# A change to a kernel

A Trainium2 kernel in Tile. Each change is traced through the code before it is run; then its result is given, and at the end why.

## The inputs

From the reference program:

~~~python
D_MODEL = 2048
BATCH = 1
SEQ = 256
DEPTH = 2
N_MIXERS = 3
ROPE_THETA = 500000.0
ROPE_FRACTION = 4
Q_BLOCK = 128
NORM_EPS = 1e-6
ADA_CHUNKS = 6
FFN_HIDDEN = -(-8 * D_MODEL // (3 * 256)) * 256
DA_HEADS = D_MODEL // 128
DA_QK_DIM = 64
DA_V_DIM = 2 * DA_QK_DIM
DA_Q_COLS = DA_HEADS * 2 * DA_QK_DIM
DA_IN = 2 * DA_Q_COLS + DA_HEADS * DA_V_DIM
SSD_INNER = 2 * D_MODEL
SSD_HEAD_DIM = 64
SSD_HEADS = SSD_INNER // SSD_HEAD_DIM
SSD_GROUPS = 8
SSD_HPG = SSD_HEADS // SSD_GROUPS
SSD_STATE = 128
SSD_CONV = 4
SSD_CHUNK = 128
SSD_CONV_DIM = SSD_INNER + 2 * SSD_GROUPS * SSD_STATE
SSD_IN = SSD_INNER + SSD_CONV_DIM + SSD_HEADS
SA_HEADS = D_MODEL // 128
SA_KV_HEADS = 4
SA_HEAD_DIM = 128
SA_REP = SA_HEADS // SA_KV_HEADS
IDX_HEADS = 16
IDX_DIM = 64
TOPK_MAX = 256
SA_IN = SA_HEADS * SA_HEAD_DIM + 2 * SA_KV_HEADS * SA_HEAD_DIM + IDX_HEADS * IDX_DIM + IDX_DIM + IDX_HEADS
kernel_name = 'hybrid_diffattn_ssd_dsa_block'
~~~

The reference program's inputs, by name, type and shape:

~~~text
x: float32 [1, 256, 2048]
c: float32 [1, 2048]
positions: int32 [1, 256]
norm1_g: float32 [2, 2048]
norm2_g: float32 [2, 2048]
ada_w: float32 [2, 2048, 12288]
ada_b: float32 [2, 12288]
ffn_w_gate_up: float32 [2, 2048, 11264]
ffn_w_down: float32 [2, 5632, 2048]
da_w_in: float32 [1, 2048, 6144]
da_w_out: float32 [1, 2048, 2048]
da_q_norm_g: float32 [1, 64]
da_k_norm_g: float32 [1, 64]
da_lambda_q1: float32 [1, 64]
da_lambda_k1: float32 [1, 64]
da_lambda_q2: float32 [1, 64]
da_lambda_k2: float32 [1, 64]
da_subln_g: float32 [1, 128]
ssd_w_in: float32 [1, 2048, 10304]
ssd_conv_w: float32 [1, 4, 6144]
ssd_conv_b: float32 [1, 6144]
ssd_dt_bias: float32 [1, 64]
ssd_a_log: float32 [1, 64]
ssd_d_skip: float32 [1, 64]
ssd_norm_g: float32 [1, 4096]
ssd_w_out: float32 [1, 4096, 2048]
sa_w_in: float32 [0, 2048, 4176]
sa_w_out: float32 [0, 2048, 2048]
sa_q_norm_g: float32 [0, 128]
sa_k_norm_g: float32 [0, 128]
sa_idx_k_norm_g: float32 [0, 64]
~~~

## The kernel

This version passes the check below. Parts that the changes do not touch are left out, as marked.

~~~python
import math
from collections import deque
from contextlib import ExitStack
import concourse.bass as bass
import concourse.tile as tile
from concourse import mybir
from concourse.bass_isa import ReduceOp
from concourse.masks import make_identity
from concourse._compat import with_exitstack
F32 = mybir.dt.float32
F32R = mybir.dt.float32r
BF16 = mybir.dt.bfloat16
I32 = mybir.dt.int32
AF = mybir.ActivationFunctionType
ALU = mybir.AluOpType
AX = mybir.AxisListType
PSUM = bass.MemoryType.PSUM
D = 2048
T = 256
F = 5632
EPS = 1e-6
NEG = -1.0e30
INV_FREQ = [1.0, 0.1939227432012558, 0.03760603070259094, 0.007292664609849453,
            0.0014142135623842478, 0.00027424818836152554, 5.3182957344688475e-05,
            1.0313385246263351e-05]
LAMBDA_INIT = 0.8 - 0.6 * math.exp(-0.3 * 0)
RAW_BUFS = 7
W_BUFS = 4
RIPE = 1
PACE = 4
EPI = 3
ADA_UNITS = 140
PIECES = {
    "da_w_in": [(c, 512) for c in range(0, 6144, 512)],
    "da_w_out": [(c, 512) for c in range(0, 2048, 512)],
    "ffn_w_gate_up": [(c, 512) for c in range(0, 11264, 512)],
    "ffn_w_down": [(c, 512) for c in range(0, 2048, 512)],
    "ssd_w_in": [(c, 512) for c in range(0, 8704, 512)] + [(8704, 384), (9088, 384), (9472, 384), (9856, 448)],
    "ssd_w_out": [(c, 512) for c in range(0, 2048, 512)],
}
GRANULES = [(0, 256), (256, 256), (512, 512), (1024, 512), (1536, 512)]
LAG = 2
class Laid:
    def __init__(self, ap, name, rows, layer=0):
        self.ap, self.pieces = ap, PIECES[name]
        self.at, n = {}, 0
        for col, w in self.pieces:
            self.at[col] = n, w
            n += w
        self.width = n
        self.base = layer * rows * n
    def unit(self, row, col, n):
        at, w = self.at[col]
        assert w == n and row % 256 == 0
        return bass.AP(tensor=self.ap.tensor, offset=self.ap.offset + self.base + row * self.width + 256 * at,
                       ap=[[2 * n, 128], [1, 2 * n]])
def lay(w, name):
    import numpy as np
    parts = []
    for m in w:
        blocks = [m[:, c:c + n].reshape(-1, 2, 128, n).transpose(0, 2, 1, 3).reshape(m.shape[0] // 256, -1)
                  for c, n in PIECES[name]]
        parts.append(np.concatenate(blocks, axis=1).reshape(-1))
    return np.ascontiguousarray(np.concatenate(parts)[None, :])
def lay_mods(w):
    import numpy as np
    parts = []
    for v, kt, n in ((0, 4, 256), (1, 4, 256), (2, 8, 128)):
        for f in range(v * D, v * D + D, n):
            parts.append(w[:, f:f + n].reshape(16 // kt, kt, 128, n).transpose(0, 2, 1, 3).reshape(-1))
    return np.ascontiguousarray(np.concatenate(parts)[None, :])
def two_pi_parts():
    r = 2.0 * math.pi
    c1 = math.floor(r * 512.0) / 512.0
    r -= c1
    c2 = math.floor(r * 2.0 ** 21) / 2.0 ** 21
    r -= c2
    c3 = math.floor(r * 2.0 ** 33) / 2.0 ** 33
    return c1, c2, c3, r - c3
@with_exitstack
def block_kernel(ctx: ExitStack, tc: tile.TileContext, x, c, positions, norm1_g, norm2_g, ada_w, ada_b,
# ... lines 82 to 92 left out
        def __init__(self, engine, key, cost):
            self.engine, self.key, self.cost = engine, key, cost
        def __getattr__(self, name):
            fn = getattr(self.engine, name)
            def issue(dst, *a, **k):
                load[self.key] += self.cost(dst, a, k)
                return fn(dst, *a, **k)
            return issue
    def columns(ap):
        n = 1
        for d in ap.shape[1:]:
            n *= d
        return n
    pe = Metered(pe, "pe", lambda d, a, k: columns(d) * (0.42 if a and a[0].dtype == F32R else 0.84) + 3)
    dve = Metered(dve, "dve", lambda d, a, k: columns(d) * 1.04 + 65)
    const = ctx.enter_context(tc.tile_pool(name="const", bufs=1))
    rawp = ctx.enter_context(tc.tile_pool(name="rawp", bufs=RAW_BUFS))
    wp = ctx.enter_context(tc.tile_pool(name="wp", bufs=W_BUFS))
    actp = ctx.enter_context(tc.tile_pool(name="actp", bufs=4))
    rowp = ctx.enter_context(tc.tile_pool(name="rowp", bufs=1))
    t2 = ctx.enter_context(tc.tile_pool(name="t2", bufs=4))
    sm = ctx.enter_context(tc.tile_pool(name="sm", bufs=16))
    psum = ctx.enter_context(tc.tile_pool(name="psum", bufs=4, space=PSUM))
    ctx.enter_context(tc.manual_schedule())
    def bank(tag):
        return psum.tile([128, 512], F32, tag=tag, name=tag, bufs={"mm": 4, "wk": 3, "po": 1}[tag])
    def tmp(name="tmp"):
        return t2.tile([128, 512], F32, tag="t2", name=name)
    def small(n, name="sm"):
        return sm.tile([128, 8], F32, tag="sm", name=name)[:, :n]
    def small128(name):
        return t2.tile([128, 512], F32, tag="t2", name=name)[:, :128]
    def bcast(ap1, n):
        return bass.AP(tensor=ap1.tensor, offset=ap1.offset, ap=[[0, 128], [1, n]])
    fifo = deque()
    lagging = []
    waiting = {"u": 0}
# ... lines 130 to 134 left out
    def take(what, n=1):
        while free[what] < n:
            yield
        free[what] -= n
    def give(what, n=1):
        free[what] += n
    active = []
    pending = deque()
    def start(gen):
        if next(gen, StopIteration) is not StopIteration:
            active.append(gen)
        return gen
    gap = {"n": 0}
    hurry = []
    def step_all():
        for g in list(active):
            if next(g, StopIteration) is StopIteration:
                active.remove(g)
        gap["n"] -= 1
        if pending and gap["n"] <= 0 and pending[0][0]():
            _, g, n = pending.popleft()
            gap["n"] = n
            if next(g, StopIteration) is not StopIteration:
                active.append(g)
    def room():
        if not ada.get("metered"):
            return True
        if max(load["dve"] + 1200.0 * len(ripe), load["dma"]) > load["pe"] + ada["metered"]:
            return False
        return True
# ... lines 165 to 183 left out
    def flush_jobs(left=0):
        while len(jobs) > left:
            jobs.popleft()()
            while ripe:
                ripe.popleft()[1]()
        while ripe:
            ripe.popleft()[1]()
    def flush_steps():
        while active or pending:
            step_all()
    def step_until(gen):
        while gen in active:
            step_all()
    def pop():
        kind, fn = fifo.popleft()
        if kind == "c":
            fn()
            return
        if waiting["u"] <= 1:
            low_parts()
        done = fn()
        waiting[kind] -= 1 if done is None else done
        if kind == "u":
            tick()
    def flush():
        low_parts()
        while fifo:
            pop()
    def call(fn):
        fifo.append(("c", fn))
    def split_unit(w, row, col, n, p=wp):
        raw = rawp.tile([128, 2, 512], F32, tag="raw", name="raw")
        load["dma"] += 1270.0
        sp.dma_start(raw.rearrange("p a n -> p (a n)")[:, :2 * n], w.unit(row, col, n))
        raw = raw.rearrange("p a n -> p (a n)")[:, :2 * n].rearrange("p (a n) -> p a n", n=n)
        wh = p.tile([128, 2, 512], F32R, tag="wh", name="wh", bufs=W_BUFS)
        wl = p.tile([128, 2, 512], F32R, tag="wl", name="wl", bufs=W_BUFS)
        act.copy(wh[:, :, :n], raw)
        low_parts()
        lagging.append(lambda: dve.tensor_tensor(wl[:, :, :n], raw, wh[:, :, :n].bitcast(F32),
                                                 op=ALU.subtract))
        return wh, wl
    def low_parts():
        while lagging:
            lagging.pop(0)()
    def push_unit(w, row, col, n, mm):
        while waiting["u"] >= limit["u"]:
            pop()
        u = split_unit(w, row, col, n)
        waiting["u"] += 1
        fifo.append(("u", lambda: mm(u)))
    def load_raw(ap):
        raw = rawp.tile([128, 2, 512], F32, tag="raw", name="raw").rearrange("p a n -> p (a n)")
        sp.dma_start(raw, ap)
        return raw
    def push_raw(ap, fn):
        while len(stream) > 3:
            stream.popleft()[1]()
        raw = load_raw(ap)
        stream.append([LAG, lambda: fn(raw)])
    def products(ps, hl, half, w, n, first, last):
        h, l = hl
        wh, wl = w
        for a in range(2):
            k = 2 * half + a
            pe.matmul(ps[:, :n], h[:, k, :], wh[:, a, :n], start=first and a == 0, stop=False)
            pe.matmul(ps[:, :n], h[:, k, :], wl[:, a, :n], start=False, stop=False)
            pe.matmul(ps[:, :n], l[:, k, :], wh[:, a, :n], start=False, stop=last and a == 1)
    def feature_products(bk, hl, half, w, n, first, last):
        h, l = hl
        wh, wl = w
        for a in range(2):
            k = 2 * half + a
            for v, m in ((wh, h), (wh, l), (wl, h)):
                for f in range(n // 128):
                    o = (f % 2) * 256
                    pe.matmul(bk()[f // 2][:, o:o + 256], v[:, a, f * 128:(f + 1) * 128],
                              m[:, k, :], start=first and a == 0 and v is wh and m is h and f % 2 == 0,
                              stop=last and a == 1 and v is wl, skip_group_check=True)
    class Banks:
        def __init__(self, tags=("mm", "mm")):
            self.tags = tags
            self.b = None
        def __call__(self):
            if self.b is None:
                self.b = [bank(t) for t in self.tags]
            return self.b
    tail = []
    def push_features(bk, hq, w, row, col, n, first, last):
        def run(u, half):
            feature_products(bk, hq(), half, u, n, first and half == 0, last and half == 1)
        for half in range(2):
            push_unit(w, row + half * 256, col, n, lambda u, half=half: run(u, half))
    def push_k4(bk, hq, w, row, col, n, first, last, keep=False, between=None):
        def run(u, half):
            def block(b):
                products(bk()[b], hq()[b], half, u, n, first and half == 0, last and half == 1)
            if keep:
                tail.append(block)
                return 0
            for b in range(2):
                block(b)
                if hurry and b == 0:
                    step_all()
            return 1
# ... lines 289 to 294 left out
    def act_tiles():
        return (actp.tile([128, 4, 256], F32R, tag="ah", name="ah"),
                actp.tile([128, 4, 256], F32R, tag="al", name="al"))
    def blocks(hl):
        return [tuple(t[:, :, b * 128:(b + 1) * 128] for t in hl) for b in range(2)]
    def split_act(parts):
        h, l = act_tiles()
        for at, src in parts:
            act.copy(at(h), src)
            dve.tensor_tensor(at(l), src, at(h).bitcast(F32), op=ALU.subtract)
        return blocks((h, l))
    ident = const.tile([128, 128], F32, name="ident")
    make_identity(nc, ident)
    class Columns:
        def __init__(self, groups, st, queue):
            self.groups = groups
            self.st = st
            for i, (_, aps) in enumerate(groups):
                r = 0
                for a in aps:
                    queue.dma_start(self.st[r:r + a.shape[0], i, :], a)
                    r += a.shape[0]
        def finish(self, i):
            t = self.groups[i][0]
            n = t.shape[1]
            ps = bank("wk")
            pe.transpose(ps[:, :n], self.st[:n, i, :], ident[:n, :n])
            dve.tensor_copy(t, ps[:, :n])
    gcols = const.tile([128, 65], F32, name="gcols")
    bias_cols = [const.tile([128, 64], F32, name=f"bias{l}") for l in range(2)]
    bias_rows = ada_b.rearrange("l (v k p) -> l v k p", v=6, p=128)
    crows = rowp.tile([16, 128], F32, tag="acc", name="crows", bufs=2)
    sp.dma_start(crows, c.rearrange("o (k p) -> (o k) p", p=128))
    cols0 = Columns([
# ... lines 329 to 332 left out
                    actp.tile([128, 8, 128], F32, tag="ah", name="stage"), act)
    xt = [const.tile([128, D], F32, name=f"x_{b}") for b in range(2)]
    xq = [[xt[b][:, q * 512:(q + 1) * 512] for q in range(4)] for b in range(2)]
    ones = const.tile([128, 1], F32, name="ones")
    pool.memset(ones, 1.0)
    neghalf = const.tile([128, 16], F32, name="neghalf")
# ... lines 339 to 342 left out
    subc = const.tile([128, 1], F32, name="subc")
    def rstd_of(ss, n, count, name, out=None):
        v = small(n, name) if out is None else out
        pool.tensor_scalar(v, ss, 1.0 / count, EPS, op0=ALU.mult, op1=ALU.add)
        pool.tensor_tensor(v, v, neghalf[:, :n], op=ALU.pow)
        return v
    ssq = [[const.tile([128, 4], F32, name=f"ssq_{l}_{b}") for b in range(2)] for l in range(2)]
    def square_sum(src, dst):
        j = tmp("junk")
        act.activation(j, src, AF.Square, accum_out=dst)
    mods = {}
    def ada_job(layer, vec, finish, gate=False):
        st = {}
        last = 16 if gate else 15
        def unit(hf, k):
            def run():
                col = vec * D + hf * 1024
                raw = rawp.tile([128, 2, 512], F32, tag="raw", name="raw")
# ... lines 361 to 366 left out
                def use():
                    if k == 0:
                        st["acc"] = rowp.tile([128, 1024], F32, tag="acc", name="acc", bufs=2)
                        dve.tensor_scalar(st["acc"], rv, cT[:, 0:1], None, op0=ALU.mult)
                    else:
                        acc = st["acc"]
                        dve.scalar_tensor_tensor(acc, rv, 1.0 / 128.0 if k == 16 else cT[:, k:k + 1], acc,
                                                 op0=ALU.mult, op1=ALU.add)
                    if k == last:
                        acc = st["acc"]
                        ripe.append([1, lambda: finish(acc, hf)])
                ripe.append([RIPE, use])
# ... lines 379 to 383 left out
    def to_cols(acc, finish, hf):
        def steps():
            if ada.get("by_pool"):
                row = rowp.tile([128, D], F32, tag="gate", name="row")
# ... lines 388 to 390 left out
                pool.dma_start(sums[hf].rearrange("k p -> (k p)")[None, :], row[0:1, 0:1024])
                t = tmp("sums")[:8, :128]
                pool.dma_start(t, sums[hf])
                for _ in range(10):
                    yield
                yield from take("wk")
                ps = bank("wk")
                pe.transpose(ps[:, :8], t, ident[:8, :8])
                yield
                finish(ps[:, :8])
                give("wk")
                return
            yield from take("wk")
            ps = bank("wk")
            for k in range(8):
                pe.matmul(ps[:, k:k + 1], acc[:, k * 128:(k + 1) * 128], ones, start=True, stop=True)
# ... lines 407 to 410 left out
    def fin_shift(key, bias):
        t = mods["T", key] = const.tile([128, 16], F32, name=f"sh{key}")
        def f(acc, hf):
            sl = slice(8 * hf, 8 * hf + 8)
            to_cols(acc, lambda ps: dve.tensor_tensor(t[:, sl], ps, bias[:, sl], op=ALU.add), hf)
        return f
    def fin_scale(key, bias, g):
        t = mods["S", key] = const.tile([128, 16], F32, name=f"sc{key}")
        def f(acc, hf):
            sl = slice(8 * hf, 8 * hf + 8)
            def finish(ps):
                dve.tensor_tensor(t[:, sl], ps, bias[:, sl], op=ALU.add)
                dve.scalar_tensor_tensor(t[:, sl], t[:, sl], 1.0, g[:, sl], op0=ALU.add, op1=ALU.mult)
            to_cols(acc, finish, hf)
        return f
    def fin_gate(key):
        def f(acc, hf):
            if hf == 0:
                mods["G", key] = rowp.tile([128, D], F32, tag="gate", name="gate")
            for i in range(2):
                o = hf * 1024 + i * 512
                pool.partition_all_reduce(mods["G", key][:, o:o + 512], acc[:, i * 512:(i + 1) * 512], 128,
                                          ReduceOp.add)
        return f
    class Norm:
        def __init__(self, par, S, Tm):
            self.par, self.S, self.Tm = par, S, Tm
            self.ps, self.r = {}, {}
            self.h, self.whole = {}, {}
        def rstd(self, b):
            s = small(1, "ssum")
            dve.tensor_reduce(s, ssq[self.par][b], axis=AX.X, op=ALU.add)
            self.r[b] = rstd_of(s, 1, D, "rstd")
        def scaled(self, b, q, on_dve=False):
            xn = tmp("xn")
            if on_dve:
                dve.tensor_scalar(xn, xq[b][q], self.r[b], None, op0=ALU.mult)
            else:
                act.mul(xn, xq[b][q], self.r[b])
            return xn
        def transposes(self, b, q, xn, tag="wk"):
            ps = bank(tag)
            for i in range(4):
                pe.transpose(ps[:, i * 128:(i + 1) * 128], xn[:, i * 128:(i + 1) * 128], ident)
            self.ps[b, q] = ps
        def finish(self, b, q, on_act=False, later=False):
            ps = self.ps.pop((b, q))
            hm = tmp("hm")
            if q not in self.whole:
                self.whole[q] = act_tiles()
# ... lines 461 to 472 left out
            for a in range(2):
                k2 = slice(2 * a, 2 * a + 2)
                act.copy(h[:, k2, :], hm3[:, k2, :])
            def low():
                for a in range(2):
                    k2 = slice(2 * a, 2 * a + 2)
                    dve.tensor_tensor(l[:, k2, :], hm3[:, k2, :], h[:, k2, :].bitcast(F32), op=ALU.subtract)
# ... lines 480 to 482 left out
        def push_q(self, q, w, col, n, bk, features=False, between=None):
            if features:
                push_features(bk, lambda: self.whole[q], w, q * 512, col, n, q == 0, q == 3)
            else:
                push_k4(bk, lambda: self.h[q], w, q * 512, col, n, q == 0, q == 3, between=between)
        def push(self, w, col, n, bk, features=False, after=None):
            for q in range(4):
                self.push_q(q, w, col, n, bk, features)
                if after and q == 1:
                    call(after)
    def ahead_unit(end, i):
        w, col, n = end["next"]
        end.setdefault("xs", []).append(split_unit(w, i * 256, col, n, end["xp"]))
    def cross(end, norm, w, col, n, bk, leave):
        resid, xs = end["resid"], end["xs"]
        def first(b, q, halves=(0, 1)):
            for i in halves:
                products(bk()[b], norm.h[q][b], i, xs[2 * q + i], n, q == 0 and i == 0, False)
# ... lines 501 to 514 left out
        low = norm.finish(0, 1, True, True)
# ... lines 516 to 520 left out
        def scale():
            xn[0] = norm.scaled(1, 0, True)
            xn[1] = norm.scaled(1, 1)
# ... lines 524 to 531 left out
        low = norm.finish(1, 1, True, True)
# ... lines 533 to 550 left out
    def residual(ps, b, ch, gate, par, final=False):
        t = tmp("res")
        dve.tensor_tensor(t, ps, gate[:, ch * 512:(ch + 1) * 512], op=ALU.mult)
        dve.tensor_tensor(xq[b][ch], xq[b][ch], t, op=ALU.add)
        if final:
            q = sp if ch == 3 else pool
            q.dma_start(out[0, b * 128:(b + 1) * 128, ch * 512:(ch + 1) * 512], xq[b][ch])
        else:
            square_sum(xq[b][ch], ssq[par][b][:, ch:ch + 1])
    def residuals(bk, ch, key, par, final=False, blocks=(0, 1)):
        for b in blocks:
            residual(bk()[b], b, ch, mods["G", key], par, final)
    ph = ExitStack()
    dc = ph.enter_context(tc.tile_pool(name="dc", bufs=1))
    op_ = ph.enter_context(tc.tile_pool(name="op", bufs=8))
    pha = ExitStack()
    dp = pha.enter_context(tc.tile_pool(name="dp", bufs=1))
    for b in range(2):
        sp.dma_start(xt[b], x[0, b * 128:(b + 1) * 128, :])
    wide = rowp.tile([128, D], F32, tag="gate", name="junk")
    rx = []
    def row_scale(b):
        s = small(1, "ssum")
        act.activation(wide, xt[b], AF.Square, accum_out=s)
        rx.append(rstd_of(s, 1, D, "rstd"))
    row_scale(0)
    ps = bank("wk")
    pe.transpose(ps[:, :16], crows, ident[:16, :16])
    cT = const.tile([128, 16], F32, name="cT")
    act.activation(cT, ps[:, :16], AF.Silu)
    cT32 = dp.tile([128, 512], F32, name="cT32").rearrange("p (k m) -> p k m", m=32)
    dve.tensor_copy(cT32, cT[:, :, None].to_broadcast([128, 16, 32]))
    row_scale(1)
    c32m = dp.tile([128, 128], F32, name="c32m")
    pool.memset(c32m, 1.0 / 32.0)
    gate0 = mods["G", "m0"] = rowp.tile([128, D], F32, tag="gate", name="gate")
    posi = dc.tile([128, 2], I32, name="posi")
    pool.dma_start(posi, positions.rearrange("o (b t) -> t (o b)", t=128))
    gbs, gcol = {}, {}
    for nm, g in (("q", q_g), ("k", k_g)):
        gbs[nm] = dc.tile([128, 16], F32, name=f"gb{nm}")
        pool.dma_start(gbs[nm], bcast(g[0], 16))
        gcol[nm] = dc.tile([128, 1], F32, name=f"gc{nm}")
        for cc in range(2):
            pool.dma_start(gcol[nm][64 * cc:64 * cc + 64, :], g[0].rearrange("(d o) -> d o", o=1))
    lv = dp.tile([128, 512], F32, tag="on", name="lv", bufs=1)[:, :256].rearrange("p (i d) -> p i d", d=64)
    for i, v in enumerate((lq1, lk1, lq2, lk2)):
        pool.dma_start(lv[:, i, :], bcast(v[0], 64))
    ls = dc.tile([128, 2], F32, name="ls")
    def rotary_tables():
        posf = dc.tile([128, 2], F32, name="posf")
        dve.tensor_copy(posf, posi)
        ang = dc.tile([128, 2, 8], F32, name="ang")
# ... lines 604 to 611 left out
        for name, off in (("sin", 0.0), ("cos", 0.25)):
            t = dc.tile([128, 2, 8], F32, name=name)
            kk = dc.tile([128, 2, 8], F32, name=name + "k")
            kh = dc.tile([128, 2, 8], F32, name=name + "h")
# ... lines 616 to 641 left out
        for nm, sc in (("q", 0.125), ("k", 1.0)):
            gb, gc = gbs[nm], gcol[nm]
            A = dc.tile([128, 2, 16], F32, name=f"A{nm}")
            Bt = dc.tile([128, 2, 16], F32, name=f"B{nm}")
# ... lines 646 to 659 left out
    nlam = dc.tile([128, 1], F32, name="nlam")
    negm = []
    for qb in range(2):
        m = dc.tile([128, 512], BF16, name=f"negm{qb}")
# ... lines 664 to 669 left out
    identb = dc.tile([128, 128], BF16, name="identb")
    dve.tensor_copy(identb, ident)
    S0 = const.tile([128, 16], F32, name="S0")
    T0 = const.tile([128, 16], F32, name="T0")
    xT = [dp.tile([128, 4, 256], F32, tag=t, name=f"x{t}", bufs=2) for t in ("qT", "qT", "kT", "kT")]
    whole, hq = {}, {}
    def turn_x(q, b):
        xn = tmp("xn")
        dve.tensor_scalar(xn, xq[b][q], rx[b], None, op0=ALU.mult)
        ps = bank("wk")
        for i in range(4):
            pe.transpose(ps[:, i * 128:(i + 1) * 128], xn[:, i * 128:(i + 1) * 128], ident)
        act.copy(xT[q][:, :, b * 128:(b + 1) * 128], ps.rearrange("p (k t) -> p k t", k=4))
    def modulate(gi):
        f, n = GRANULES[gi]
        hms = []
        for k in range(f // 128, (f + n) // 128, 2):
            q, half = k // 4, k % 4 // 2
            if q not in whole:
                whole[q] = act_tiles()
                hq[q] = blocks(whole[q])
            hm = tmp("hm").rearrange("p (k t) -> p k t", k=2)
            hms.append((k // 2, whole[q], slice(2 * half, 2 * half + 2), hm))
            for i in range(2):
# ... lines 694 to 696 left out
        for _, (h, l), k2, hm in hms:
            act.copy(h[:, k2, :], hm)
        yield
        for at, (h, l), k2, hm in hms:
# ... lines 701 to 703 left out
    def item(vec, f, u):
        at = ((vec * 8 + f // 256) * 4 + u) * 131072
        return bass.AP(tensor=ada_m.tensor, offset=ada_m.offset + at, ap=[[1024, 128], [1, 1024]])
    def sums_of(vec, f, n, tag):
        st, items = {}, []
        def use(raw, sub, u):
            if sub == 0 and u == 0:
                st["ps"] = bank(tag)
            o = sub * 256
            for a in range(4):
                k = 4 * u + a
                pe.matmul(st["ps"][32 * a:32 * a + 32, o:o + 256], cT32[:, k, :], raw[:, a * 256:(a + 1) * 256],
                          start=(u == 0), stop=(u == 3), tile_position=(0, 32 * a), skip_group_check=True)
            if u == 3 and o + 256 == n:
                st["sb"] = tmp("adasb")
                act.copy(st["sb"][:, :n], st["ps"][:, :n])
        for sub in range(n // 256):
            for u in range(4):
                items.append((item(vec, f + 256 * sub, u), lambda raw, sub=sub, u=u: use(raw, sub, u)))
        return st, items
    def granule(gi):
        f, n = GRANULES[gi]
# ... lines 726 to 728 left out
        for vec in range(2):
            st, items = sums_of(vec, f, n, ("po", "wk")[vec])
            def finish(vec=vec, st=st):
                ps2 = bank("wk")
                for i in range(nk):
                    pe.matmul(ps2[:, i:i + 1], st["sb"][:, i * 128:(i + 1) * 128], c32m[:, 0:1], start=True, stop=True)
                t = S0 if vec else T0
                dve.tensor_tensor(t[:, sl], ps2[:, :nk], b_cols[0, vec][:, sl], op=ALU.add)
                if vec:
                    dve.scalar_tensor_tensor(t[:, sl], t[:, sl], 1.0, n1c[0][:, sl], op0=ALU.add, op1=ALU.mult)
                    active.append(modulate(gi))
# ... lines 740 to 742 left out
    def gate_load():
        c = gate["next"]
        if c < 16 and not gate["raws"]:
            gate["next"] += 1
            for u in range(2):
                at = (64 + 2 * c + u) * 131072
                gate["raws"].append(load_raw(bass.AP(tensor=ada_m.tensor, offset=ada_m.offset + at,
                                                     ap=[[1024, 128], [1, 1024]])))
    def gate_sum():
# ... lines 752 to 754 left out
        c = gate["next"] - 1
        ps = bank("mm")
        for u, raw in enumerate(raws):
            for a in range(8):
# ... lines 759 to 761 left out
        sb = small128("gsum")
        act.copy(sb, ps[:, 0:128])
        def steps():
            yield
            pe.matmul(ps[:, 128:256], c32m, sb, start=True, stop=True, skip_group_check=True)
            yield
            o = slice(c * 128, c * 128 + 128)
            dve.tensor_tensor(gate0[:, o], gate0[:, o], ps[:, 128:256], op=ALU.add)
# ... lines 770 to 775 left out
    def epilogue(nm, dst, n, src):
# ... lines 777 to 779 left out
        for b in range(2):
            sq = tmp("sq")
            act.activation(sq, src[b], AF.Square)
            sqs.append(sq)
# ... lines 784 to 798 left out
        for b in range(2):
            rt = dp.tile([128, 8, 16], F32, tag="rt", name="rt", bufs=2)
# ... lines 801 to 811 left out
        for b in range(2):
            yield from take("wk")
            ps = bank("wk")
            for h in range(4):
                pe.transpose(ps[:, h * 128:(h + 1) * 128], src[b][:, h * 128:(h + 1) * 128], ident)
            yield
            act.activation(dst[:, :, b * 128:(b + 1) * 128], ps.rearrange("p (h t) -> p h t", h=4),
# ... lines 819 to 822 left out
    def complete(n):
        hg, i = keys[n]
        if i == 2:
            ready[n] = part[n]
            return
        def steps():
            while hg >= 2 and begun[hg - 2] < 3:
                yield
            nm = "qk"[i]
            dst = dp.tile([128, 4, 256], F32, tag=f"{nm}T", name=f"{nm}T", bufs=2)
            yield from epilogue(nm, dst, n, part[n])
        start(steps())
# ... lines 835 to 838 left out
    def attend(hg, qb, heads):
# ... lines 840 to 842 left out
        yield from take("wk", 2)
        sc = [bank("wk"), bank("wk")]
        s3 = [t.rearrange("p (h k) -> p h k", k=nk) for t in sc]
        for cc in range(2):
# ... lines 847 to 885 left out
        yield from take("wk")
        ps = bank("wk")
        p3 = ps.rearrange("p (h k) -> p h k", h=nh)
        for i in range(nh):
            for kb in range(qb + 1):
                pe.transpose(p3[:, i, kb * 128:(kb + 1) * 128], e[0][:, i, kb * 128:(kb + 1) * 128], ident)
        yield
        a = e[0]
        act.copy(a, p3)
        give("wk")
        yield
# ... lines 897 to 899 left out
        if heads[0] == 0:
            yield from take("po")
            pos[hg, qb] = bank("po")
        while (hg, qb) not in pos:
            yield
# ... lines 905 to 914 left out
        yield
        sq = tmp("osq")
        ss = small(4, "oss")
        for h in range(4):
# ... lines 919 to 927 left out
        on = dp.tile([128, 512], F32, tag="on", name="on", bufs=1)
# ... lines 929 to 933 left out
        yield from take("wk")
        ps = bank("wk")
        for h in range(4):
            pe.transpose(ps[:, h * 128:(h + 1) * 128], on[:, h * 128:(h + 1) * 128], ident)
        give("on")
        yield
        ps3 = ps.rearrange("p (h t) -> p h t", h=4)
        oh = op_.tile([128, 4, 128], F32R, tag="oh", name="oh")
        ol = op_.tile([128, 4, 128], F32R, tag="ol", name="ol")
# ... lines 943 to 950 left out
    rq = [[dc.tile([128, 8], F32, name=f"rq{hg}_{b}") for b in range(2)] for hg in range(4)]
    hold = {}
    def put_aside(n, bk):
        hg, i = keys[n]
        fresh = n not in part
        if fresh:
            tag = ("oh", "ol", "v")[i]
            part[n] = [(dp if i == 2 else op_).tile([128, 4, 128], F32, tag=tag, name=f"part{tag}",
                                                    bufs=8).rearrange("p a n -> p (a n)") for b in range(2)]
        for b in range(2):
            if fresh:
                act.copy(part[n][b], bk[b])
            else:
                dve.tensor_tensor(part[n][b], part[n][b], bk[b], op=ALU.add)
# ... lines 965 to 969 left out
        def run(u):
            assert half in made_halves
            for b in range(2):
                products(bk()[b], hq[q][b], half % 2, u, 512, first, last)
                if hurry and b == 0:
                    step_all()
# ... lines 976 to 978 left out
    A, B = 6, 12
# ... lines 980 to 986 left out
    def stays(at):
        n, others = order[at][0], set()
        for m, _ in order[at + 1:]:
            if m == n:
                return len(others) < 2
            others.add(m)
        return False
# ... lines 994 to 1016 left out
    def ada_items(n):
        for _ in range(n):
            if todo:
                (ap, use), finish = todo.popleft()
                push_raw(ap, use)
                if finish:
                    stream.append([LAG + 1, finish])
    open_ = set()
    pace = 0.0
    for at, (n, half) in enumerate(order):
# ... lines 1027 to 1032 left out
        if at in (3, 4, 6, 7, 9, 10):
# ... lines 1034 to 1057 left out
    def until_output(g):
        while len(oT[g]) < 2:
            step_all()
    def keep_sum():
        for b in range(2):
            act.copy(aside[b], bks[0]()[b])
    def read_x(b, qs):
        for q in qs:
            pool.dma_start(xq[b][q], x[0, b * 128:(b + 1) * 128, q * 512:(q + 1) * 512])
    def add_sums(ch):
        assert gate["next"] == 16 and not gate["raws"], gate["next"]
        if ch == 2:
            flush_jobs()
        for b in range(2):
            ps = (bks[ch] if ch else rest)()[b]
            if ch == 0:
                dve.tensor_tensor(aside[b], aside[b], ps, op=ALU.add)
                ps = aside[b]
            residual(ps, b, ch, mods["G", "m0"], 1)
        if ch == 0:
            read_x(0, (2, 3))
    def attention_over():
        flush_steps()
        hurry.clear()
        read_x(1, range(4))
        pha.close()
        phx = end["phx"] = ExitStack()
        end["xp"] = phx.enter_context(tc.tile_pool(name="xp0", bufs=1))
# ... lines 1086 to 1097 left out
        push_k4(bks[ch] if ch else rest, lambda g=g: oT[g], wo, g * 512, ch * 512, 512, ch == 0 or ch == 3 and g == 0,
                g == 3, ch == 3 and g >= 2, between=lambda ahead=ahead: [ahead_unit(end, i) for i in ahead])
        if (ch, g) in ((0, 3), (2, 3), (3, 0)):
            call(lambda i={0: 1, 2: 0, 3: 2}[ch]: add_sums(i))
    def leave_da():
        end["phx"].close()
        ph.close()
    def dump(end):
        flush()
        for b in range(2):
            for t in tail:
                t(b)
            end["resid"](b)
        end["leave"]()
        for b in range(2):
            sp.dma_start(out[0, b * 128:(b + 1) * 128, :], xt[b])
    end.update(resid=lambda b: residuals(bks[3], 3, "m0", 1, blocks=(b,)), leave=leave_da)
    if upto == "da":
        dump(end)
        return
    def ffn(layer, end, first_jobs, final):
        key = f"f{layer}"
        st = {}
        top, low = ExitStack(), ExitStack()
        wgu, wdn = ffn_gu[layer], ffn_dn[layer]
        norm = Norm(1, mods["S", key], mods["T", key])
        def enter():
            end["leave"]()
            if layer == 0:
                ssd_consts()
            st["low"] = low.enter_context(tc.tile_pool(name=f"low{layer}", bufs=1))
            st["top"] = top.enter_context(tc.tile_pool(name=f"top{layer}", bufs=1))
            first_jobs()
            ada.update(rate=len(jobs) / 164, metered=0, by_pool=True)
        aT = []
        def gate_done(bk, sg):
            for b in range(2):
                t = tmp("sg")
                act.activation(t, bk()[b], AF.Silu)
                sg.append(t)
        def up_done(j, bk, sg):
            for b in range(2):
                dve.tensor_tensor(sg[b], sg[b], bk()[b], op=ALU.mult)
            def rest():
                yield
                t = st["top" if j < 6 else "low"].tile([128, 4, 256], F32, name=f"aT_{j}")
                for b in range(2):
                    ps = bank("wk")
                    for i in range(4):
                        pe.transpose(ps[:, i * 128:(i + 1) * 128], sg[b][:, i * 128:(i + 1) * 128], ident)
                    act.copy(t[:, :, b * 128:(b + 1) * 128], ps.rearrange("p (k t) -> p k t", k=4))
                aT.append(t)
            active.append(rest())
        hl = {}
        def split(j):
            hl[j] = split_act([(lambda t, a=a: t[:, 2 * a:2 * a + 2, :], aT[j][:, 2 * a:2 * a + 2, :])
                               for a in range(2)])
        for j in range(11):
            sg = []
            bk = Banks()
            if j == 0:
                cross(end, norm, wgu, 0, 512, bk, enter)
            else:
                norm.push(wgu, j * 512, 512, bk)
            call(lambda bk=bk, sg=sg: gate_done(bk, sg))
            bk = Banks()
            norm.push(wgu, F + j * 512, 512, bk, after=(lambda: split(0)) if j == 10 else None)
            call(lambda j=j, bk=bk, sg=sg: up_done(j, bk, sg))
            if layer == 0 and j in (2, 4):
                call(ssd_load if j == 2 else ssd_finish)
        nxt = {"next": (ssd_in[0], 9856, 448)}
        def down():
            flush_jobs()
            ada_job(layer, 5, fin_gate(key), gate=True)
            ada["rate"] = 34 / 72
        def free_top():
            top.close()
            if not final:
                phx = ExitStack()
                nxt["xp"] = phx.enter_context(tc.tile_pool(name=f"xp{layer + 1}", bufs=1))
                nxt["leave"] = lambda: (phx.close(), low.close())
        call(down)
        bks = [Banks(t) for t in (("mm", "mm"), ("mm", "mm"), ("wk", "wk"), ("wk", "po"))]
        order = [(j, ch) for j in range(9) for ch in range(4)]
        order += [(j, ch) for j in (9, 10) for ch in range(3)] + [(9, 3), (10, 3)]
        for j, ch in order:
            if (j, ch) == (0, 2):
                call(flush_steps)
            if not final and (j, ch) in ((9, 0), (9, 1), (9, 2), (10, 0)):
                ahead_unit(nxt, ch if j == 9 else 3)
            push_k4(bks[ch], lambda j=j: hl[j], wdn, j * 512, ch * 512, 512, j == 0, j == 10, j >= 9 and ch == 3)
            if ch == 0 and j < 10:
                call(lambda j=j: split(j + 1))
            if (j, ch) == (6, 0):
                call(free_top)
            if j == 10 and ch < 3:
                if ch == 0:
                    call(flush_jobs)
                call(lambda ch=ch: residuals(bks[ch], ch, key, 0, final))
        nxt["resid"] = lambda b: residuals(bks[3], 3, key, 0, final, blocks=(b,))
        if final:
            flush()
            for b in range(2):
                for t in tail:
                    t(b)
                nxt["resid"](b)
            low.close()
        return nxt
    H = {}
    def ssd_consts():
        const2 = ctx.enter_context(tc.tile_pool(name="const2", bufs=1))
        for nm, n in (("cw0", 96), ("cw1", 96), ("cb", 80), ("dsk", 64), ("aneg", 64), ("dtb", 64)):
            H[nm] = const2.tile([128, n], F32, name=nm)
    def ssd_load():
        cwv = conv_w[0].rearrange("w (k p) -> (w k) p", p=128)
        H["cols"] = Columns([(H["cw0"], [cwv[0:96]]), (H["cw1"], [cwv[96:192]]),
                             (H["cb"], [conv_b[0].rearrange("(k p) -> k p", p=128),
                                        ssd_ng[0].rearrange("(k p) -> k p", p=128)])],
                            rawp.tile([128, 8, 128], F32, tag="raw", name="stage"), pool)
        for nm, v in (("dsk", d_skip), ("aneg", a_log), ("dtb", dt_bias)):
            act.dma_start(H[nm], bcast(v[0], 64))
    def ssd_finish():
        for i in range(3):
            H["cols"].finish(i)
        act.activation(H["aneg"], H["aneg"], AF.Exp)
        dve.tensor_scalar(H["aneg"], H["aneg"], -1.0, None, op0=ALU.mult)
    def jobs0():
        ada_job(1, 0, fin_shift("m1", b_cols[1, 0]))
        ada_job(1, 1, fin_scale("m1", b_cols[1, 1], n1c[1]))
        ada_job(1, 3, fin_shift("f1", b_cols[1, 3]))
        ada_job(1, 4, fin_scale("f1", b_cols[1, 4], n2c[1]))
# ... lines 1229 to 1233 left out
    S = {}
    norm = Norm(0, mods["S", "m1"], mods["T", "m1"])
    acd = tc.dram_tile([64, 256], F32, name="acd")
    def enter():
        end["leave"]()
        S["y0"] = ph.enter_context(tc.tile_pool(name="y0", bufs=1))
        sd = phd.enter_context(tc.tile_pool(name="sd", bufs=1, side="right"))
        S["cb"] = sd.tile([128, 8, 384], F32, name="cb")
        for nm in ("dt", "acum"):
            S[nm] = sd.tile([128, 2, 64], F32, name=nm)
        for nm in ("toend", "eac1"):
            S[nm] = sd.tile([128, 64], F32, name=nm)
        S["gp"] = phd.enter_context(tc.tile_pool(name="gp", bufs=1, side="right"))
        bp = S["bp"] = phb.enter_context(tc.tile_pool(name="bp", bufs=1, side="right"))
        S["all1"] = bp.tile([128, 128], F32, name="all1")
        pool.memset(S["all1"], 1.0)
        tri = S["tri"] = bp.tile([128, 128], F32, name="tri")
# ... lines 1251 to 1253 left out
        S["bc"] = bp.tile([128, 16, 256], F32, name="bc")
        ada_job(1, 2, fin_gate("m1"), gate=True)
        ada.update(rate=0.0)
    def tap(j, ct):
        t = H[f"cw{j // 2}"]
        i = (j % 2) * 48 + ct
        return t[:, i:i + 1]
    def conv_tile(src, d, ct):
        act.activation(d, src, AF.Identity, bias=H["cb"][:, ct:ct + 1], scale=tap(3, ct))
        for j in range(3):
            m = 3 - j
            dve.scalar_tensor_tensor(d[:, m:], src[:, :256 - m], tap(j, ct), d[:, m:], op0=ALU.mult, op1=ALU.add)
    def conv_features(banks, n, dst, cts):
        for k in range(n):
            conv_tile(banks[k // 2][:, (k % 2) * 256:(k % 2) * 256 + 256], dst[:, k, :], cts + k)
            yield
        act.activation(dst, dst, AF.Silu)
        yield
    def conv_tokens(banks, n, dst, cts):
        for b in range(2):
            act.copy(dst[:, :, b * 128:(b + 1) * 128], banks[b][:, :n * 128].rearrange("p (k c) -> p k c", k=n))
        yield
        def transposes(p):
            ps = bank("wk")
            for i in range(min(2, n - p)):
                for b in range(2):
                    pe.transpose(ps[:, i * 256 + b * 128:i * 256 + (b + 1) * 128],
                                 dst[:, p + i, b * 128:(b + 1) * 128], ident)
            return ps
        yield from take("wk")
        ps = transposes(0)
# ... lines 1285 to 1295 left out
    def step_sizes(ps):
        bp, dt, acum = S["bp"], S["dt"], S["acum"]
        xr, e, z, z2, s = [bp.tile([128, 2, 64], F32, name=f"dt_{i}") for i in range(5)]
        for b in range(2):
# ... lines 1300 to 1317 left out
        dve.tensor_tensor(s, s, z, op=ALU.mult)
        dve.scalar_tensor_tensor(dt, xr, 0.0, s, op0=ALU.max, op1=ALU.add)
        dve.tensor_tensor(z, dt, H["aneg"][:, None, :].to_broadcast([128, 2, 64]), op=ALU.mult)
        yield
        yield from take("wk")
        ps = bank("wk")
        for b in range(2):
            pe.matmul(ps[:, b * 64:(b + 1) * 64], S["tri"], z[:, b, :], start=True, stop=True)
# ... lines 1326 to 1333 left out
        yield from take("wk")
        ps = bank("wk")
        for b in range(2):
            pe.transpose(ps[0:64, b * 128:(b + 1) * 128], acum[:, b, :], ident)
        yield
        at = bp.tile([64, 256], F32, name="at")
# ... lines 1340 to 1343 left out
    def state_products():
        bc, cb, tri = S["bc"], S["cb"], S["tri"]
        for g in range(8):
            yield from take("wk")
            ps = bank("wk")
            pe.matmul(ps[:, 0:256], bc[:, g, 0:128], bc[:, 8 + g, :], start=True, stop=True)
            pe.matmul(ps[:, 256:384], bc[:, g, 128:256], bc[:, 8 + g, 128:256], start=True, stop=True)
            if g % 2:
                yield
            dve.tensor_tensor(cb[:, g, 0:128], ps[:, 0:128], tri, op=ALU.mult)
            act.copy(cb[:, g, 128:256], ps[:, 128:256])
            dve.tensor_tensor(cb[:, g, 256:384], ps[:, 256:384], tri, op=ALU.mult)
            give("wk")
        yield
        phb.close()
        S["y1"] = ph.enter_context(tc.tile_pool(name="y1", bufs=1))
        S["gq"] = phq.enter_context(tc.tile_pool(name="gq", bufs=1, side="right"))
        load_decay(0)
        yield
    def hb(ap):
        return ap[:, :, None].to_broadcast([128, 8, 64])
    def h3(ap):
        return ap.rearrange("p (h d) -> p h d", d=64)
    def x_steps(g, banks):
        gp, h0 = S["gp"], 8 * g
        xc = gp.tile([128, 4, 256], F32, tag="xc", name="xc")
        yield from conv_features(banks, 4, xc, 4 * g)
        for b in range(2):
            yield from take("wk")
            ps = bank("wk")
            for i in range(4):
                pe.transpose(ps[:, i * 128:(i + 1) * 128], xc[:, i, b * 128:(b + 1) * 128], ident)
            yield
            if b == 0:
                while g and ("done", g - 1) not in S:
                    yield
                xdt = S["xdt", g] = gp.tile([128, 2, 512], F32, tag="xdt", name="xdt")
                xsd = S["xsd", g] = gp.tile([128, 2, 512], F32, tag="xsd", name="xsd")
            dve.tensor_tensor(h3(xdt[:, b, :]), h3(ps), hb(S["dt"][:, b, h0:h0 + 8]), op=ALU.mult)
            dve.tensor_tensor(h3(xsd[:, b, :]), h3(ps), hb(H["dsk"][:, h0:h0 + 8]), op=ALU.mult)
            give("wk")
    def load_decay(g):
        abc = S["abc", g] = S["gq"].tile([128, 8, 256], F32, tag="abc", name="abc")
        sp.dma_start(abc, bass.AP(tensor=acd.tensor, offset=acd.offset + 8 * g * 256,
                                  ap=[[0, 128], [256, 8], [1, 256]]))
    def y_steps(g, banks):
# ... lines 1390 to 1392 left out
        sz = S["gq"].tile([128, 2, 512], F32, tag="sz", name="sz")
# ... lines 1394 to 1404 left out
        def masked(b):
            cbd = cb[:, g, 0:128] if b == 0 else cb[:, g, 256:384]
            dve.tensor_tensor(dec[b], dec[b], cbd[:, None, :].to_broadcast([128, 8, 128]), op=ALU.mult)
        def intra(b):
            py = bank("wk")
            for h in range(8):
                pe.matmul(py[:, h * 64:(h + 1) * 64], dec[b][:, h, :], xdt[:, b, h * 64:(h + 1) * 64],
                          start=True, stop=True)
            return py
# ... lines 1414 to 1424 left out
        py0 = intra(0)
        xe = tmp("xe")
        dve.tensor_tensor(h3(xe), h3(xdt[:, 0, :]), hb(S["toend"][:, h0:h0 + 8]), op=ALU.mult)
        yield
# ... lines 1429 to 1434 left out
        yield from take("po")
        pi = bank("po")
        pe.matmul(pi, cb[:, g, 128:256], xe, start=True, stop=True)
        dve.tensor_tensor(y[0], y[0], sz[:, 0, :], op=ALU.mult)
# ... lines 1439 to 1442 left out
        square_sum(y[0], ss[0])
        yi = tmp("yi")
        dve.tensor_tensor(h3(yi), h3(pi), hb(S["eac1"][:, h0:h0 + 8]), op=ALU.mult)
        dve.tensor_tensor(y[1], y[1], yi, op=ALU.add)
# ... lines 1447 to 1457 left out
        yT = S["yT", g] = S["y0" if g < 4 else "y1"].tile([128, 2, 4, 128], F32, name=f"yT{g}")
        for b in range(2):
            yield from take("wk")
            ps = bank("wk")
            for i in range(4):
                pe.transpose(ps[:, i * 128:(i + 1) * 128], y[b][:, i * 128:(i + 1) * 128], ident)
            if b:
                S["done", g] = True
# ... lines 1466 to 1474 left out
    for col, n in ((9856, 448), (8192, 512), (8704, 384), (9088, 384), (9472, 384)):
# ... lines 1476 to 1488 left out
                def then():
                    yield from last
                    yield from state_products()
# ... lines 1492 to 1494 left out
        call(take_bc)
    hl = {}
    def split(cp, g):
        if g == 7 and cp == 0:
            flush_steps()
        hl[cp, g] = split_act([(lambda t, b=b: t[:, :, b * 128:(b + 1) * 128], S["yT", g][:, b]) for b in range(2)])
    call(lambda: ada.update(rate=len(jobs) / ADA_UNITS))
    for g in range(8):
        bk = Banks()
        norm.push(wi, 4096 + g * 512, 512, bk, True)
        def take_x(g=g, bk=bk):
            if g:
                step_until(xg[g - 1])
            xg[g] = start(x_steps(g, bk()))
# ... lines 1509 to 1511 left out
        def take_z(g=g, bk=bk):
            yg[g] = start(y_steps(g, bk()))
# ... lines 1514 to 1516 left out
    def free_work():
        phq.close()
        phd.close()
        phx = ExitStack()
        nxt["xp"] = phx.enter_context(tc.tile_pool(name="xp_s", bufs=1))
        nxt["leave"] = lambda: (phx.close(), ph.close())
# ... lines 1523 to 1533 left out
    for g, ch in order:
# ... lines 1535 to 1540 left out
        if g >= 4 and g < 6 and ch >= 2:
            ahead_unit(nxt, 2 * (g - 4) + ch - 2)
        push_k4(bks[ch], lambda cp=cp, g=g: hl[cp, g], wo, g * 512, ch * 512, 512, g == 0, g == 7, g >= 6 and ch == 3)
        if g == 7 and ch < 3:
            if ch == 0:
# ... lines 1546 to 1553 left out
_INS = ['x', 'c', 'positions', 'norm1_g', 'norm2_g', 'ada_w', 'ada_b', 'ada_m', 'ffn_w_gate_up', 'ffn_w_down',
# ... lines 1555 to 1557 left out
def kernel(**inputs):
# ... lines 1559 to 1563 left out
    for name in _INS:
# ... lines 1565 to 1571 left out
        args.append(nc.dram_tensor(f"in_{name}", a.shape, mybir.dt.from_np(a.dtype), kind="ExternalInput").ap())
    o = nc.dram_tensor("out_0", (1, T, D), F32, kind="ExternalOutput").ap()
# ... lines 1574 to 1578 left out
~~~

## The check

Each version is built for the chip and then run in the instruction-level simulator with its race detector on. The run must end, and the outputs must be finite and agree with the reference within bounds. A version can fail by a data race, a semaphore race, a deadlock, NaN or inf, wrong values, a read of memory that it has not written, or a refusal by the build. The simulator fills memory that was never written with NaN and refuses most reads of bytes that still belong to an earlier tile. Tile gives a tile its slot at its first write; tiles of one tag take their slots in the order in which the code first writes them, while other ready work may be reordered; a deadlock over slots is found when the kernel is built.

## Change 1, to the kernel above

~~~diff
--- before.py
+++ after.py
@@ -11,6 +11,7 @@
 F32R = mybir.dt.float32r
 BF16 = mybir.dt.bfloat16
 I32 = mybir.dt.int32
+U16 = mybir.dt.uint16
 AF = mybir.ActivationFunctionType
 ALU = mybir.AluOpType
 AX = mybir.AxisListType
@@ -1140,18 +1141,24 @@
                 dve.tensor_tensor(sg[b], sg[b], bk()[b], op=ALU.mult)
             def rest():
                 yield
-                t = st["top" if j < 6 else "low"].tile([128, 4, 256], F32, name=f"aT_{j}")
+                t = st["top" if j < 6 else "low"].tile([128, 8, 256], U16, name=f"aT_{j}")
                 for b in range(2):
-                    ps = bank("wk")
-                    for i in range(4):
-                        pe.transpose(ps[:, i * 128:(i + 1) * 128], sg[b][:, i * 128:(i + 1) * 128], ident)
-                    act.copy(t[:, :, b * 128:(b + 1) * 128], ps.rearrange("p (k t) -> p k t", k=4))
+                    halves = st["low"].tile([128, 1024], U16, tag="halves", name="halves", bufs=2)
+                    act.copy(halves.rearrange("p (h n) -> p h n", h=2),
+                             sg[b].bitcast(U16).rearrange("p (n h) -> p h n", h=2))
+                    yield
+                    act.dma_start_transpose(t[:, :, b * 128:(b + 1) * 128], halves)
+                    yield
                 aT.append(t)
             active.append(rest())
         hl = {}
+        def word(j, a):
+            w = st["low"].tile([128, 512], F32, tag="word", name="word", bufs=2)
+            act.copy(w.bitcast(U16).rearrange("p (k t h) -> p h k t", k=2, h=2),
+                     aT[j].rearrange("p (h k) t -> p h k t", h=2)[:, :, 2 * a:2 * a + 2, :])
+            return w.rearrange("p (k t) -> p k t", k=2)
         def split(j):
-            hl[j] = split_act([(lambda t, a=a: t[:, 2 * a:2 * a + 2, :], aT[j][:, 2 * a:2 * a + 2, :])
-                               for a in range(2)])
+            hl[j] = split_act([(lambda t, a=a: t[:, 2 * a:2 * a + 2, :], word(j, a)) for a in range(2)])
         for j in range(11):
             sg = []
             bk = Banks()
~~~

### Trace

1. The diff, hunk by hunk.
 - A dtype name `U16` is added.
 - In `rest`, `aT_j` changes from F32 `[128,4,256]` to U16 `[128,8,256]`. The PSUM `wk` bank and its four PE transposes per block are removed. A new tag `halves` (U16 `[128,1024]`, 2 bufs, pool `low`) is filled by `act.copy` and consumed by `act.dma_start_transpose`. The generator goes from one yield to five.
 - A new `word(j, a)` allocates tag `word` (F32 `[128,512]`, 2 bufs, pool `low`) and rejoins the halves.
 - `split` feeds `word(j, a)` to `split_act` instead of a slice of `aT[j]`.

2. Is the split into halves exact? `sg[b].bitcast(U16)` is `[128,1024]`, viewed `(n h)` with h innermost. Word n of 512 has its low half at 2n and its high half at 2n+1. The output view `(h n)` puts low halves at 0..511 and high halves at 512..1023. Both views are `[128,2,512]`. ScalarE computes in fp32, by the Trainium skill's activation page. Every integer up to 65535 is below 2^24, so an identity copy returns the same integer. Because the dtype is U16 and not BF16, no bit pattern is taken for a NaN. The instruction touches only SBUF, so the 4-byte PSUM write rule does not apply.

3. Is the DMA transpose legal? It is issued from `act`, a HWDGE queue. The destination is SBUF, elements are 2 bytes, and the source has 128 partitions, a multiple of 16. The destination offset is b·256 bytes, 32-byte aligned, and nothing accumulates. The skill's DMA page states these conditions and all are met, though its dtype row names bf16 and fp16 rather than uint16; the operation only moves bits. The builder's acceptance of uint16 and of a three-dimensional destination is not on the page.

4. Shape of the transpose: the source `[128 tokens, 1024]` goes to `t[:, :, b*128:(b+1)*128]`, which is `[128, 8, 128]`. In blocks of 128 columns, column kk·128+p of token t lands at `t[p, kk, b*128+t]`. With column h·512 + k·128 + p, kk = 4h + k. Block 0 is low halves of features 0..127, block 4 the high halves of the same features, and block 7 the high halves of features 384..511. Blocks b=0 and b=1 write disjoint 128-column ranges, so all 8·256 elements are written.

5. Does `word` invert that? `aT[j]` is viewed `(h k)` with h=2, k=4, which matches kk = 4h+k. The slice `2*a:2*a+2` gives `[128,2,2,256]`. The target `w.bitcast(U16)` has 1024 elements, `(k t h)` = 2·256·2, viewed `p h k t`, also `[128,2,2,256]`. The low half goes to offset 0 and the high half to offset 1 of each word. Three free dimensions fit the 4-D operand form. For a=0 features k=0,1 come back, for a=1 k=2,3. The returned `[128,2,256]` agrees with `t[:, 2*a:2*a+2, :]` in `split_act`. The fp32 words are thus restored bit for bit, as the former identity transposes aimed to deliver.

6. Slots of `word`: the list in `split` calls `word(j,0)` and `word(j,1)` before `split_act` starts, so two tiles live at once in 2 bufs. Each is read by `act.copy(at(h), src)` and the DVE subtract. The next `split` writes a third tile after those readers in program order; its wait is on earlier work. One buf would have blocked here, two do not.

7. Slots of `halves`: trip b=0 writes slot 0, b=1 slot 1, and the next j's b=0 waits for the earlier transpose DMA, issued long before. ACT only waits on a DMA already in its queue. No cycle appears.

8. Does `sg` live too long? It lies in `t2`, four slots. The read of `sg[0]` now comes in the second step of `rest`, and of `sg[1]` in the fourth. Between `up_done(j)` and `gate_done(j+1)` eight units are popped, each calling `tick()`, whose body is left out. Even if the `sg` pair of j were still held, the next pair fills four slots exactly; a fifth holder would be `tmp("sums")`. With one step per unit, `sg[1]` is read by the fourth unit, and the question closes apart from the unseen `tick`.

9. Is `aT[j]` in the list when read? Six steps are now needed. Generators advance in list order and start sixteen units apart, so appends stay in order of j. `split(0)` runs in the j == 10 up phase. `split(1)` runs after (0,0). `aT_10` is started just before the down phase, and `if (j, ch) == (0, 2): call(flush_steps)` drains it before `split(10)`, which follows (9,0).

10. Does a pool close early? `free_top` at (6,0) is called after `split(7)`, so aT_0..5 in `top` have been read. `low` closes at `nxt["leave"]` or at the final `low.close()`, after `split(10)`. Its new tags share that lifetime.

11. Space: `aT_j` keeps 4096 bytes. `low` grows by 2·2048 + 2·2048 = 8 KiB, from 20 to 28 KiB. Printed pools beside it: rawp 28, wp 32, actp 32, rowp 16, t2 8, sm 0.5, const about 18, const2 about 2 KiB. With `low` 28 and `xp` 32 after `free_top` this is near 196.5 KiB; with `top` 24 in place of `xp` it is lower. About 208 KiB is usable, so some 11 KiB remain, subject to lines left out.

12. Ordering: Tile tracks act copy to DMA to act copy through `halves` and `t`, including DMA completion. All printed transpose DMAs come from the one `act` queue, so the skill's warning about two transposing streams finds no second stream. The removed PE transposes took their PSUM slots with them; no `give` or `take` was tied to them.

13. Weighing: no fault follows from the printed lines. The riskiest new access is `act.dma_start_transpose` into the strided `t[:, :, b*128:(b+1)*128]`; it is closed by the `(h k) t` view in `word`, which matches the block order, and by Tile's dependency on `t`. What remains is a refusal by the builder over the uint16 or three-dimensional form, or unseen space. The forecast is a pass.

Verdict before the run: it passes the check (chance of passing: 73 in 100).

### Result

The version passed the check. It also gave the right result on a Trainium2 chip.

## Why change 1 passed

A near version deadlocked:

~~~text
DeadlockException: Deadlock detected!
Tile word_8952 (needed by I-8953, InstTensorCopy from kernel.py::1157) is waiting for a slot of tag 't2' of pool 't2' (bufs=4); all of that tag's slots are held by sg_8864, sg_8866, sums_8924, word_8950.
Tile raw_9099 (needed by I-9100, InstDMACopy from kernel.py::367) is waiting for a slot of tag 'raw' (without tag= or offset=, a tile's tag is its name) of pool 'rawp' (bufs=7); all of that tag's slots are held by raw_8944, raw_8972, raw_8990, raw_9008, raw_9026, raw_9048, raw_9069.
If the tiles on a line above must be live at the same time, raise bufs= for their tag or give some of them another tag.
[cut]
~~~

From that version to this one:

~~~diff
--- before.py
+++ after.py
@@ -1144,5 +1144,5 @@
                 t = st["top" if j < 6 else "low"].tile([128, 8, 256], U16, name=f"aT_{j}")
                 for b in range(2):
-                    halves = t2.tile([128, 1024], U16, tag="t2", name="halves")
+                    halves = st["low"].tile([128, 1024], U16, tag="halves", name="halves", bufs=2)
                     act.copy(halves.rearrange("p (h n) -> p h n", h=2),
                              sg[b].bitcast(U16).rearrange("p (n h) -> p h n", h=2))
@@ -1154,5 +1154,5 @@
         hl = {}
         def word(j, a):
-            w = tmp("word")
+            w = st["low"].tile([128, 512], F32, tag="word", name="word", bufs=2)
             act.copy(w.bitcast(U16).rearrange("p (k t h) -> p h k t", k=2, h=2),
                      aT[j].rearrange("p (h k) t -> p h k t", h=2)[:, :, 2 * a:2 * a + 2, :])
~~~

The tightest place is `split(0)`, called by `after=(lambda: split(0)) if j == 10 else None` inside the last `up` pass. The list passed to `split_act` runs `word(0,0)` and `word(0,1)` before the first reader of either is issued, so both need a slot at once. At that point the two `sg` tiles that `gate_done` wrote for j = 10 still wait for `up_done`, and a shift or scale job may hold a `sums` tile.

In the near version `word` used `tmp("word")`, tag `t2` with `bufs=4`. Its message lists `sg_8864`, `sg_8866`, `sums_8924` and `word_8950` as the holders, while `word_8952` waits: five tiles for four slots. The reads that free `sg` and `word_8950` come later in the code. That this is `split(0)` is likely; the message gives no j. The full `raw` tag on its second line is likely a consequence.

Here `st["low"].tile([128, 512], F32, tag="word", name="word", bufs=2)` gives the pair its own two slots, whose earlier readers were all issued before.

The trace in hindsight. Step 6 decided it: "two tiles live at once in 2 bufs", with the third waiting only on readers already issued. Step 8 counted `t2` holders (two `sg` pairs, then `sums`) but did not set `split(0)` beside the `sg` pair of j = 10 and a `sums` tile, which is why the private tag matters. Recounted, six steps in step 9 and 28 KiB for `low` and about 196.5 KiB in step 11 hold. Step 8 rested on the left-out `tick`; step 11 on left-out allocations. The result settles the doubts about uint16, the three-dimensional destination and space for this build; the chip run separately shows the transposed words came back right there.

To carry over. Where `tc.manual_schedule()` fixes the engines' order and a helper's new tiles are all written before their first reader is issued, count them together with every tile of that tag still awaiting a later reader at that call, including those of concurrent jobs; a tag of its own sized to the simultaneous tiles removes that dependence.
